# Three input projections (dk, dv, cqk) moved from fp32 matmuls to hi/lo split float32r matmuls, streamed in quarter slabs across ScalarE, VectorE and TensorE

A Trainium2 kernel in raw Bass, reviewed for correctness before it was run.

## The reference

~~~python
import math
import jax, jax.numpy as jnp
from jax import lax
import numpy as np
D_MODEL = 2048
BATCH = 1
SEQ = 256
DEPTH = 2
CHUNK = 64
D_MIX = D_MODEL
N_MIXERS = 4
GROUP_W = D_MIX // N_MIXERS
LRU_HEADS = 4
LRU_BLOCK = GROUP_W // LRU_HEADS
LRU_CONV = 4
LRU_C = 8.0
SCONV_W = 3
GLA_HEADS = 4
GLA_DK = GROUP_W // (2 * GLA_HEADS)
GLA_DV = GROUP_W // GLA_HEADS
GLA_RANK = 16
GLA_TAU = 16.0
ATT_HEADS = 4
ATT_HD = GROUP_W // ATT_HEADS
ATT_PREV_CHUNKS = 8
ATT_BAND = ATT_PREV_CHUNKS + 1
REL_CLIP = 256
N_GROUPS = 4
EXPERTS_PER_GROUP = 4
N_EXPERTS = N_GROUPS * EXPERTS_PER_GROUP
TOP_K = 2
D_EXPERT = D_MODEL // 4
LN_EPS = 1e-5
RMS_EPS = 1e-6
DN_ALPHA = (2 * DEPTH) ** 0.25
DN_BETA = (8 * DEPTH) ** -0.25
IN_SPLITS = (GROUP_W, GROUP_W,
             GROUP_W, GROUP_W, GROUP_W,
             GLA_HEADS * GLA_DK, GLA_HEADS * GLA_DK, GROUP_W, GROUP_W, GLA_RANK,
             GROUP_W, GROUP_W, GROUP_W)
D_IN = sum(IN_SPLITS)
SPLIT_POINTS = tuple(int(p) for p in np.cumsum(IN_SPLITS)[:-1])
kernel_name = 'hybrid_parallel_mixers_hier_moe_deepnorm'
def layer_norm(x, g, b):
    xf = x.astype(jnp.float32)
    mu = jnp.mean(xf, -1, keepdims=True)
    var = jnp.mean(jnp.square(xf - mu), -1, keepdims=True)
    return ((xf - mu) * lax.rsqrt(var + LN_EPS)).astype(x.dtype) * g + b
def causal_dwconv(x, w):
    k, c = w.shape
    return lax.conv_general_dilated(x, w[:, None, :].astype(x.dtype), window_strides=(1,),
                                    padding=[(k - 1, 0)],
                                    dimension_numbers=('NWC', 'WIO', 'NWC'),
                                    feature_group_count=c)
def rg_lru(u, w_a, b_a, w_x, b_x, lam):
    bn, s, _ = u.shape
    ub = u.reshape(bn, s, LRU_HEADS, LRU_BLOCK)
    r = jax.nn.sigmoid(jnp.einsum('bshi,hij->bshj', ub, w_a).reshape(bn, s, GROUP_W) + b_a)
    i = jax.nn.sigmoid(jnp.einsum('bshi,hij->bshj', ub, w_x).reshape(bn, s, GROUP_W) + b_x)
    log_a = (-LRU_C * r.astype(jnp.float32)) * jax.nn.softplus(-lam.astype(jnp.float32))
    a = jnp.exp(log_a)
    mult = jnp.sqrt(-jnp.expm1(2.0 * log_a))
    bterm = mult * (i * u).astype(jnp.float32)
    def combine(c1, c2):
        a1, b1 = c1
        a2, b2 = c2
        return a1 * a2, a2 * b1 + b2
    _, h = lax.associative_scan(combine, (a, bterm), axis=1)
    return h.astype(u.dtype)
def gla(q, k, v, g, a_lr, w_a2, b_a2, norm_w):
    f32 = jnp.float32
    bn, s, _ = q.shape
    nc = s // CHUNK
    q = q.reshape(bn, nc, CHUNK, GLA_HEADS, GLA_DK).astype(f32) * (GLA_DK ** -0.5)
    k = k.reshape(bn, nc, CHUNK, GLA_HEADS, GLA_DK).astype(f32)
    v = v.reshape(bn, nc, CHUNK, GLA_HEADS, GLA_DV).astype(f32)
    log_alpha = jax.nn.log_sigmoid((a_lr @ w_a2 + b_a2).astype(f32)) / GLA_TAU
    log_alpha = log_alpha.reshape(bn, nc, CHUNK, GLA_HEADS, GLA_DK)
    bcum = jnp.cumsum(log_alpha, axis=2)
    b_last = bcum[:, :, -1]
    q_dec = q * jnp.exp(bcum)
    k_inv = k * jnp.exp(-bcum)
    k_end = k * jnp.exp(b_last[:, :, None] - bcum)
    scores = jnp.einsum('bnthk,bnshk->bnhts', q_dec, k_inv)
    causal = jnp.tril(jnp.ones((CHUNK, CHUNK), dtype=bool))
    scores = jnp.where(causal, scores, 0.0)
    o_intra = jnp.einsum('bnhts,bnshv->bnthv', scores, v)
    chunk_kv = jnp.einsum('bnshk,bnshv->nbhkv', k_end, v)
    decay = jnp.exp(b_last).transpose(1, 0, 2, 3)
    def step(state, inp):
        d, kv = inp
        return state * d[..., None] + kv, state
    s0 = jnp.zeros((bn, GLA_HEADS, GLA_DK, GLA_DV), f32)
    _, prev = lax.scan(step, s0, (decay, chunk_kv))
    o_inter = jnp.einsum('bnthk,nbhkv->bnthv', q_dec, prev)
    o = o_intra + o_inter
    o = o * lax.rsqrt(jnp.mean(o * o, -1, keepdims=True) + RMS_EPS)
    o = o.reshape(bn, s, GROUP_W).astype(g.dtype) * norm_w
    return o * jax.nn.silu(g)
def chunk_local_attention(q, k, v, rel_bias):
    f32 = jnp.float32
    bn, s, _ = q.shape
    nc = s // CHUNK
    q = q.reshape(bn, nc, CHUNK, ATT_HEADS, ATT_HD)
    k = k.reshape(bn, nc, CHUNK, ATT_HEADS, ATT_HD)
    v = v.reshape(bn, nc, CHUNK, ATT_HEADS, ATT_HD)
    pad = ((0, 0), (ATT_PREV_CHUNKS, 0), (0, 0), (0, 0), (0, 0))
    kp = jnp.pad(k, pad)
    vp = jnp.pad(v, pad)
    band_idx = jnp.arange(nc)[:, None] + jnp.arange(ATT_BAND)[None, :]
    kb = kp[:, band_idx].reshape(bn, nc, ATT_BAND * CHUNK, ATT_HEADS, ATT_HD)
    vb = vp[:, band_idx].reshape(bn, nc, ATT_BAND * CHUNK, ATT_HEADS, ATT_HD)
    scores = jnp.einsum('bnqhd,bnkhd->bnhqk', q, kb).astype(f32) * (ATT_HD ** -0.5)
    qpos = jnp.arange(CHUNK)
    kpos = jnp.arange(ATT_BAND * CHUNK) - ATT_PREV_CHUNKS * CHUNK
    rel_idx = jnp.clip(qpos[:, None] - kpos[None, :], -REL_CLIP, REL_CLIP) + REL_CLIP
    bias = rel_bias[:, rel_idx].astype(f32)
    valid = (jnp.arange(nc)[:, None] - ATT_PREV_CHUNKS + jnp.arange(ATT_BAND)[None, :]) >= 0
    valid = jnp.repeat(valid, CHUNK, axis=1)
    scores = jnp.where(valid[None, :, None, None, :], scores + bias, -jnp.inf)
    p = jax.nn.softmax(scores, axis=-1).astype(v.dtype)
    o = jnp.einsum('bnhqk,bnkhd->bnqhd', p, vb)
    return o.reshape(bn, s, GROUP_W)
def hier_moe(x, w_rg, b_rg, w_re, b_re, w_gate, w_up, w_down):
    f32 = jnp.float32
    bn, s, d = x.shape
    xt = x.reshape(-1, d)
    g_prob = jax.nn.softmax((xt @ w_rg).astype(f32) + b_rg.astype(f32), axis=-1)
    g_val, g_idx = lax.top_k(g_prob, 1)
    e_logits = ((xt @ w_re).astype(f32) + b_re.astype(f32)).reshape(-1, N_GROUPS, EXPERTS_PER_GROUP)
    g_onehot = jax.nn.one_hot(g_idx[:, 0], N_GROUPS, dtype=f32)
    e_in_group = jnp.einsum('tg,tge->te', g_onehot, e_logits)
    e_val, e_loc = lax.top_k(e_in_group, TOP_K)
    e_w = jax.nn.softmax(e_val, axis=-1) * g_val
    e_idx = g_idx * EXPERTS_PER_GROUP + e_loc
    combine = jnp.sum(jax.nn.one_hot(e_idx, N_EXPERTS, dtype=f32) * e_w[..., None], axis=1)
    combine = combine.astype(x.dtype)
    out = jnp.zeros_like(xt)
    for e in range(N_EXPERTS):
        h = jax.nn.silu(xt @ w_gate[e]) * (xt @ w_up[e])
        out = out + combine[:, e:e + 1] * (h @ w_down[e])
    return out.reshape(bn, s, d)
def setup_inputs(seed: int = 0) -> dict:
    key = jax.random.key(seed)
    ks = jax.random.split(key, 32)
    f32 = jnp.float32
    L = DEPTH
    def nrm(k, shape, scale):
        return jax.random.normal(k, shape, f32) * scale
    a_c = jax.random.uniform(ks[9], (L, GROUP_W), f32, 0.9, 0.999)
    a_base = a_c ** (1.0 / LRU_C)
    lru_lam = jnp.log(a_base) - jnp.log1p(-a_base)
    return {
        'x': nrm(ks[0], (BATCH, SEQ, D_MODEL), 1.0),
        'ln0_g': 1.0 + nrm(ks[1], (D_MODEL,), 0.02),
        'ln0_b': nrm(ks[2], (D_MODEL,), 0.02),
        'w_in': nrm(ks[3], (L, D_MODEL, D_IN), D_MODEL ** -0.5),
        'conv_a_w': nrm(ks[4], (L, LRU_CONV, GROUP_W), LRU_CONV ** -0.5),
        'conv_a_b': nrm(ks[5], (L, GROUP_W), 0.02),
        'lru_wa': nrm(ks[6], (L, LRU_HEADS, LRU_BLOCK, LRU_BLOCK), LRU_BLOCK ** -0.5),
        'lru_ba': nrm(ks[7], (L, GROUP_W), 0.02),
        'lru_wx': nrm(ks[8], (L, LRU_HEADS, LRU_BLOCK, LRU_BLOCK), LRU_BLOCK ** -0.5),
        'lru_bx': nrm(ks[10], (L, GROUP_W), 0.02),
        'lru_lam': lru_lam,
        'conv_b_w': nrm(ks[11], (L, SCONV_W, GROUP_W), SCONV_W ** -0.5),
        'gla_wa2': nrm(ks[12], (L, GLA_RANK, GLA_HEADS * GLA_DK), GLA_RANK ** -0.5),
        'gla_ba2': nrm(ks[13], (L, GLA_HEADS * GLA_DK), 0.02),
        'gla_norm_w': 1.0 + nrm(ks[14], (L, GROUP_W), 0.02),
        'att_rel_bias': nrm(ks[15], (L, ATT_HEADS, 2 * REL_CLIP + 1), 0.1),
        'w_out': nrm(ks[16], (L, D_MIX, D_MODEL), DN_BETA * D_MIX ** -0.5),
        'ln1_g': 1.0 + nrm(ks[17], (L, D_MODEL), 0.02),
        'ln1_b': nrm(ks[18], (L, D_MODEL), 0.02),
        'w_rg': nrm(ks[19], (L, D_MODEL, N_GROUPS), D_MODEL ** -0.5),
        'b_rg': nrm(ks[20], (L, N_GROUPS), 0.01),
        'w_re': nrm(ks[21], (L, D_MODEL, N_EXPERTS), D_MODEL ** -0.5),
        'b_re': nrm(ks[22], (L, N_EXPERTS), 0.01),
        'w_gate': nrm(ks[23], (L, N_EXPERTS, D_MODEL, D_EXPERT), D_MODEL ** -0.5),
        'w_up': nrm(ks[24], (L, N_EXPERTS, D_MODEL, D_EXPERT), D_MODEL ** -0.5),
        'w_down': nrm(ks[25], (L, N_EXPERTS, D_EXPERT, D_MODEL), DN_BETA * D_EXPERT ** -0.5),
        'ln2_g': 1.0 + nrm(ks[26], (L, D_MODEL), 0.02),
        'ln2_b': nrm(ks[27], (L, D_MODEL), 0.02),
    }
def reference(x, ln0_g, ln0_b, w_in, conv_a_w, conv_a_b, lru_wa, lru_ba, lru_wx, lru_bx, lru_lam,
              conv_b_w, gla_wa2, gla_ba2, gla_norm_w, att_rel_bias, w_out, ln1_g, ln1_b,
              w_rg, b_rg, w_re, b_re, w_gate, w_up, w_down, ln2_g, ln2_b):
    h = layer_norm(x, ln0_g, ln0_b)
    for l in range(DEPTH):
        z = h @ w_in[l]
        (a_x, a_g, b_b, b_c, b_h, c_q, c_k, c_v, c_g, c_a, d_q, d_k, d_v) = jnp.split(z, SPLIT_POINTS, axis=-1)
        u = causal_dwconv(a_x, conv_a_w[l]) + conv_a_b[l]
        y_a = rg_lru(u, lru_wa[l], lru_ba[l], lru_wx[l], lru_bx[l], lru_lam[l]) * jax.nn.gelu(a_g)
        y_b = b_b * causal_dwconv(b_c * b_h, conv_b_w[l])
        y_c = gla(c_q, c_k, c_v, c_g, c_a, gla_wa2[l], gla_ba2[l], gla_norm_w[l])
        y_d = chunk_local_attention(d_q, d_k, d_v, att_rel_bias[l])
        mix = jnp.concatenate([y_a, y_b, y_c, y_d], axis=-1) @ w_out[l]
        h = layer_norm(DN_ALPHA * h + mix, ln1_g[l], ln1_b[l])
        ffn = hier_moe(h, w_rg[l], b_rg[l], w_re[l], b_re[l], w_gate[l], w_up[l], w_down[l])
        h = layer_norm(DN_ALPHA * h + ffn, ln2_g[l], ln2_b[l])
    return h
_drawn_inputs = setup_inputs
def setup_inputs(seed=0):
    import zlib
    import numpy as np
    out = dict(_drawn_inputs(seed))
    spreads = {}
    factors = {'conv_a_b': 3.297,
     'lru_ba': 64.0,
     'lru_bx': 59.693,
     'gla_wa2': 3.016,
     'gla_ba2': 8.0,
     'gla_norm_w': 8.0,
     'att_rel_bias': 8.0,
     'b_rg': 8.0,
     'b_re': 25.691}
    for name, (base, spread) in spreads.items():
        noise = np.random.default_rng([zlib.crc32(name.encode()), seed]).standard_normal(out[name].shape)
        drawn = base * np.exp(spread * noise) if base else spread * noise
        out[name] = __import__('jax').numpy.asarray(drawn.astype(out[name].dtype))
    for name, factor in factors.items():
        out[name] = (out[name] * factor).astype(out[name].dtype)
    return out
~~~

## The kernel before

This version passed the check below.

Parts that the change does not touch are left out, as marked.

~~~python
from contextlib import ExitStack
import numpy as np
import concourse.bass as bass
from concourse import mybir
F32 = mybir.dt.float32
F32R = mybir.dt.float32r
I32 = mybir.dt.int32
U32 = mybir.dt.uint32
ALU = mybir.AluOpType
ACT = mybir.ActivationFunctionType
AX = mybir.AxisListType
P = 128
BLK = 64
KB = 256
SLOTS = 3
HALVES = 2 * SLOTS
BIG = 3.0e38
NEG = -1.0e30
W_IN = [("dq", 4112), ("dk", 4624), ("dv", 5136), ("cqk", 2560), ("cv", 3072), ("cg", 3584),
        ("ax", 0), ("ag", 512), ("bc", 1536), ("bh", 2048), ("bb", 1024)]
C_A = 4096
RANK = 16
ROWS = {"conv_a_w": (0, 16), "conv_a_b": (16, 4), "lru_ba": (20, 4), "lru_bx": (24, 4), "lru_lam": (28, 4),
        "conv_b_w": (32, 12), "gla_ba2": (44, 2), "gla_norm_w": (46, 4)}
NROWS = 50
class Signal:
    def __init__(self, sem, per_layer):
        self.sem, self.per_layer = sem, per_layer
    def at(self, layer, k):
        return layer * self.per_layer + k
def trunk(nc, x, ln0_g, ln0_b, w_in, conv_a_w, conv_a_b, lru_wa, lru_ba, lru_wx, lru_bx, lru_lam, conv_b_w,
          gla_wa2, gla_ba2, gla_norm_w, att_rel_bias, w_out, ln1_g, ln1_b, w_rg, b_rg, w_re, b_re,
          w_gate, w_up, w_down, ln2_g, ln2_b, out):
    _, T, D = x.shape
    L, E = w_gate.shape[0], w_gate.shape[1]
    F = w_gate.shape[3]
    KD = D // P
    KF = F // P
    NT = T // P
    CH = 64
    NC = T // CH
    HEADS = 4
    G = w_rg.shape[2]
    NR = G + E
    S = 2 * T
    SP_ = S + BLK
    N_IN = len(W_IN)
    N_OUT = D // 512
    FIRST_E = N_IN + N_OUT
    PER_SLOT = (FIRST_E + 3 * E) // SLOTS
    assert (FIRST_E + 3 * E) % SLOTS == 0 and FIRST_E % SLOTS == 0 and T == 256 and D == 2048 and F == 512
    ALPHA = float((2 * L) ** 0.25)
    LN_EPS, RMS_EPS = 1e-5, 1e-6
    LRU_C, TAU = 8.0, 16.0
    ctx = ExitStack()
    with ctx:
        def sb(name, shape, dt=F32):
            return ctx.enter_context(nc.sbuf_tensor(name, shape, dt))
        def semaphore(name):
            return ctx.enter_context(nc.semaphore(name))
        def signal(name, per_layer):
            return Signal(semaphore(name), per_layer)
        def next_address():
            return (nc.sbuf_base + 31) // 32 * 32
        ring_at = next_address()
        ring = sb("ring", [P, SLOTS, KD * 512])
        h = sb("h", [P, NT, D])
        arena_at = next_address()
        arena = sb("arena", [P, 88 * KB])
        def part(name, shape, at):
            return nc.alloc_sbuf_tensor_at(name, shape, F32R, offset=at)
        def area(kib, words):
            return arena[:, kib * KB:kib * KB + words]
        def unit(kib):
            return area(kib, 1024)
        def blocks(ap, n):
            return ap.rearrange("p (b t) -> p b t", b=n)
        hT = area(0, KD * T).rearrange("p (k t) -> p k t", k=KD)
        mixT = area(16, KD * T).rearrange("p (k t) -> p k t", k=KD)
        a_qT, a_kT, a_v, a_H = unit(32), unit(36), unit(40), unit(44)
        a_P = blocks(area(48, HEADS * 384), HEADS)
        a_PT = blocks(area(54, HEADS * 384), HEADS)
        c_qk, c_v, c_g = unit(60), unit(64), unit(68)
        c_bcum, c_t1 = area(72, 512), area(74, 512)
        c_qd, c_ki, c_ke = area(76, 512), area(78, 512), area(80, 512)
        c_aT, c_wa2 = area(82, T), area(83, 256)
        c_wca = area(84, KD * 32).rearrange("p (k r) -> p k r", k=KD)
        c_keT = area(86, 512).rearrange("p (t c) -> p t c", t=NT)
        c_scT = blocks(unit(32), 8)
        c_state = area(36, 3 * 256).rearrange("p (n b v) -> p n b v", n=3, b=2)
        c_sq, c_rs = unit(44), unit(48)
        r_x, r_g, r_u, r_r, r_i = unit(52), unit(56), unit(60), unit(40), unit(76)
        r_w = area(80, 1024).rearrange("p (m h j) -> p m h j", m=2, h=HEADS)
        r_t = unit(32)
        b_c, b_h, b_cv, b_p = unit(64), unit(68), unit(72), unit(36)
        ring_lo = part("ring_lo", [P, SLOTS, KD, 512], ring_at)
        mix_lo = part("mix_lo", [P, KD, T], arena_at + 16 * 1024)
        mix_hi = part("mix_hi", [P, KD, T], arena_at + 36 * 1024)
        w_hi = [part("w_hi_0", [P, 8, 512], arena_at), part("w_hi_1", [P, 8, 512], arena_at + 56 * 1024)]
        xgT = area(0, KD * SP_).rearrange("p (k s) -> p k s", k=KD)
        yT = area(36, KD * SP_).rearrange("p (k s) -> p k s", k=KD)
        ySort = area(0, 4 * D).rearrange("p (b n) -> p b n", b=4)
        hot = area(36, 2 * S).rearrange("p (t s) -> p t s", t=NT)
        hotw = area(40, 2 * S).rearrange("p (t s) -> p t s", t=NT)
        xe = area(72, KD * BLK).rearrange("p (k s) -> p k s", k=KD)
        hmid, sgate = area(76, 256), area(77, 256)
        hmT = area(82, 2 * P).rearrange("p (q n) -> p q n", q=2)
        yraw = area(83, 1024)
        pw = area(78, 4 * T).rearrange("p (b t) -> p b t", b=4)
        gb = area(56, 2 * D).rearrange("p (m n) -> p m n", m=2)
        par_rows = area(32, P)
        ident, ones, before, anti = sb("ident", [P, P]), sb("ones", [P, P]), sb("before", [P, P]), sb("anti", [P, P])
        causal = sb("causal", [P, P])
        lo_row, hi_row = sb("lo_row", [1, P]), sb("hi_row", [1, P])
# ... lines 115 to 131 left out
        def small(at, shape):
            n = int(np.prod(shape))
            ap = arena[:, 48 * KB + at:48 * KB + at + n]
            if len(shape) == 2:
                return ap.rearrange("p (a b) -> p a b", b=shape[1])
            return ap.rearrange("p (a b c) -> p a b c", b=shape[1], c=shape[2])
# ... lines 138 to 143 left out
        M = small(192, (3, NT, 16))
# ... lines 145 to 149 left out
        ps = ctx.enter_context(nc.psum_tensor("ps", [P, 8, 512], F32))
        def banks(b, n):
            return ps[:, b:b + n, :].rearrange("p b n -> p (b n)")
        def slab(slot):
            return ring[:, slot, :].rearrange("p (k n) -> p k n", k=KD)
        def slab_down(slot):
            return ring[:, slot, :].rearrange("p (k n) -> p k n", k=KF)
        slab_loaded = [[semaphore(f"slab_loaded_{s}{i}") for i in range(2)] for s in range(SLOTS)]
        half_used = semaphore("half_used")
        x_loaded = [semaphore(f"x_loaded_{t}") for t in range(NT)]
        par_loaded, lnc_loaded, lnc0_loaded = semaphore("par_loaded"), semaphore("lnc_loaded"), semaphore("lnc0_loaded")
        small_loaded = signal("small_loaded", 16 * 6)
        pads_ready = semaphore("pads_ready")
        router_loaded = signal("router_loaded", 16 * 4)
        lru_loaded = signal("lru_loaded", 16 * 2)
        gb0_loaded = semaphore("gb0_loaded")
        gb1_loaded, gb2_loaded = signal("gb1_loaded", 32), signal("gb2_loaded", 32)
        stored = semaphore("stored")
        consts = semaphore("consts")
        par_T, par_ready = semaphore("par_T"), semaphore("par_ready")
        sp_in, sp_exp, cs_ready = semaphore("sp_in"), semaphore("sp_exp"), semaphore("cs_ready")
        var_ready, std_ready, xn_ready = (semaphore(n) for n in ("var_ready", "std_ready", "xn_ready"))
        xnT_done, hT_act, hT_dve = (semaphore(n) for n in ("xnT_done", "hT_act", "hT_dve"))
        h_ready = semaphore("h_ready")
        acc_full = signal("acc_full", 2 * (N_IN + N_OUT))
        z_evac = signal("z_evac", 2 * (N_IN - 1))
        res_add = signal("res_add", 2 * N_OUT)
        att_scores, att_max, att_exp, att_prob = (signal(n, 1) for n in ("att_scores", "att_max", "att_exp", "att_prob"))
        att_pT, att_pTs, att_o, att_done = (signal(n, 1) for n in ("att_pT", "att_pTs", "att_o", "att_done"))
        ca_done, ca_evac, la_done, la_abs, la_ln, bc_ready = (
            signal(n, 1) for n in ("ca_done", "ca_evac", "la_done", "la_abs", "la_ln", "bc_ready"))
        exps_ready, qk_ready, bl_ready, dec_ready = (signal(n, 1) for n in ("exps_ready", "qk_ready", "bl_ready", "dec_ready"))
        ke_T, ke_evac, gsc_done, gsc_evac = (signal(n, 1) for n in ("ke_T", "ke_evac", "gsc_done", "gsc_evac"))
        kv_done, state_ready, go_done, sq_ready, ms_done, ms_sqrt, gla_done = (
            signal(n, 1) for n in ("kv_done", "state_ready", "go_done", "sq_ready", "ms_done", "ms_sqrt", "gla_done"))
        u_ready, gates_done, sig_ready, at_ready, om_ready, mult_ready, lru_done, gates_free = (
            signal(n, 1) for n in ("u_ready", "gates_done", "sig_ready", "at_ready", "om_ready", "mult_ready",
                                   "lru_done", "gates_free"))
        mixb_ready = signal("mixb_ready", 2)
        mix_rounded, mix_split = signal("mix_rounded", 2), signal("mix_split", 2)
        w_rounded, w_split, w_used = (signal(n, 2 * N_OUT) for n in ("w_rounded", "w_split", "w_used"))
        lgp_done, lgp_ready = signal("lgp_done", 1), signal("lgp_ready", 1)
        fold_ready = semaphore("fold_ready")
        logits_done, ex_in, ex_ready, m_ready, ranks_done, tab_ready, hot_ready = (
            signal(n, 1) for n in ("logits_done", "ex_in", "ex_ready", "m_ready", "ranks_done", "tab_ready", "hot_ready"))
        pwT_done, pw_ready = (signal(n, 1) for n in ("pwT_done", "pw_ready"))
        cur_ready = semaphore("cur_ready")
        gath_done = signal("gath_done", KD)
        gath_act, gath_dve = signal("gath_act", KD // 2), signal("gath_dve", KD // 2)
        xe_ready, gu_done, sg_ready, hm_ready, hmT_done, hmT_ready, y_done, yraw_ready, yt_done, y_evac = (
            semaphore(n) for n in ("xe_ready", "gu_done", "sg_ready", "hm_ready", "hmT_done", "hmT_ready", "y_done",
                                   "yraw_ready", "yt_done", "y_evac"))
        yS_done = signal("yS_done", 16)
        yS_act, yS_dve = signal("yS_act", 8), signal("yS_dve", 8)
        sc_done, ffn_add = signal("sc_done", 2 * N_OUT), signal("ffn_add", 2 * N_OUT)
        block = ctx.enter_context(nc.Block())
        def expert_row(eng, row, e):
            hi = {0: S, 1: T // BLK, 2: 4096}[row]
            return eng.value_load(tabi[0:1, row, bass.ds(e, 1)], min_val=1 if row == 1 else 0, max_val=hi)
        def bank_order(head):
            return (head % 2) * 2 + head // 2
        def block_start(first, j):
            return nc.s_assert_within(first + j * BLK, 0, S, skip_runtime_bounds_check_because=
                                      "a block starts at or before its expert's last slot")
        @block.sync
        def _(sp_eng):
            eng = sp_eng
            def load(l, slab_index, slot, halves):
                eng.wait_ge(half_used, l * (2 * (FIRST_E + 3 * E)) + (2 * slab_index + 2))
                for i, (dst, src) in enumerate(halves):
                    eng.dma_start(dst, src()).then_inc(slab_loaded[slot][i], 16)
            for t in range(NT):
                eng.dma_start(h[:, t, :], x[0, t * P:t * P + P, :]).then_inc(x_loaded[t], 16)
            with eng.Fori(0, L) as l:
                for s, (_, c0) in enumerate(W_IN):
                    src = w_in[bass.ds(l, 1), :, c0:c0 + 512].rearrange("o (p k) n -> p (o k) n", k=KD)
                    eng.wait_ge(half_used, l * (2 * (FIRST_E + 3 * E)) + max(2 * s + 2, 4))
                    for i in (1, 0):
                        eng.dma_start(slab(s % SLOTS)[:, 8 * i:8 * i + 8, :], src[:, 8 * i:8 * i + 8, :]
                                      ).then_inc(slab_loaded[s % SLOTS][i], 16)
                for c in range(N_OUT):
                    s = N_IN + c
                    src = w_out[bass.ds(l, 1), :, c * 512:c * 512 + 512].rearrange("o (k p) n -> p (o k) n", p=P)
                    eng.wait_ge(half_used, l * (2 * (FIRST_E + 3 * E)) + (2 * s + 2))
                    for i in (1, 0):
                        eng.dma_start(slab(s % SLOTS)[:, 8 * i:8 * i + 8, :], src[:, 8 * i:8 * i + 8, :]
                                      ).then_inc(slab_loaded[s % SLOTS][i], 16)
                def load_expert(e, first):
                    before_it = l * (2 * (FIRST_E + 3 * E)) + 2 * (FIRST_E + 3 * e)
                    for i in range(2):
                        eng.wait_ge(half_used, before_it + (4 if first else 2 * i + 2))
                        for m, w in enumerate((w_gate, w_up)):
                            src = w.rearrange("l e d f -> (l e) d f")[bass.ds(l * E + e, 1)].rearrange(
                                "o (p k) n -> p (o k) n", k=KD)
                            eng.dma_start(slab(m)[:, 8 * i:8 * i + 8, :], src[:, 8 * i:8 * i + 8, :]
                                          ).then_inc(slab_loaded[m][i], 16)
                    src = w_down.rearrange("l e f d -> (l e) f d")[bass.ds(l * E + e, 1)].rearrange(
                        "o (k p) n -> p (o k) n", p=P)
# ... lines 248 to 300 left out
        def _(eng):
# ... lines 302 to 319 left out
            for c in range(0, 8, 2):
                eng.wait_ge(xnT_done, c + 1)
                for k in (2 * c, 2 * c + 1):
                    last = eng.activation(hT[:, k, :], ps[:, c, (k % 2) * T:(k % 2) * T + T], ACT.Identity,
                                          bias=lnc[:, 0, 1, k:k + 1], scale=lnc[:, 0, 0, k:k + 1])
                last.then_inc(hT_act, 1)
            vectors = []
            for l in range(L):
                vectors += [(ln1_g[l], ln1_b[l]), (ln2_g[l], ln2_b[l])]
            for n, pair in enumerate(vectors):
                for m, v in enumerate(pair):
                    eng.dma_start(lnc[:, n + 1, m, :], v.rearrange("(p k) -> p k", k=KD)).then_inc(lnc_loaded, 16)
            eng.wait_ge(sp_in, 1)
            eng.activation(sp[:, 1, :], sp[:, 1, :], ACT.Exp).then_inc(sp_exp, 1)
            with eng.Fori(0, L) as l:
                eng.wait_ge(h_ready, (2 * l + 1) * NT)
                rb = att_rel_bias[bass.ds(l, 1)]
                src = bass.AP(tensor=rb.tensor, offset=rb.offset + P + 1,
                              ap=[[1, P], [att_rel_bias.shape[2], HEADS], [1, T]])
                eng.dma_start(blocks(a_H, HEADS), src).then_inc(small_loaded.sem, 16)
                eng.wait_ge(pads_ready, l + 1)
                for c in range(4):
                    eng.dma_start(c_wa2[32 * c:32 * c + RANK, :], gla_wa2[bass.ds(l, 1)].rearrange("o r c -> (o r) c")
                                  ).then_inc(small_loaded.sem, 16)
                eng.dma_start(c_wca[:, :, 0:RANK], w_in[bass.ds(l, 1), :, C_A:C_A + RANK].rearrange("o (p k) n -> p (o k) n", k=KD)
                              ).then_inc(small_loaded.sem, 16)
                dest = {"dq": a_qT, "dk": a_kT, "dv": a_v, "cqk": c_qk, "cv": c_v, "cg": c_g, "ax": r_x, "ag": r_g,
                        "bc": b_c, "bh": b_h}
                def evacuate(s, func=ACT.Copy, scale=1.0):
                    d = dest[W_IN[s][0]]
                    for i in range(2):
                        eng.wait_ge(acc_full.sem, acc_full.at(l, 2 * s + i + 1))
                        eng.activation(d[:, i * 512:i * 512 + 512], ps[:, i, :], func, scale=scale
                                       ).then_inc(z_evac.sem, 1)
                evacuate(0, scale=float(P) ** -0.5)
                evacuate(1)
                evacuate(2)
                evacuate(3)
                eng.wait_ge(att_max.sem, att_max.at(l, 1))
                for hd in range(HEADS):
                    eng.activation(a_P[:, hd, 0:P], ps[:, 2 + hd, 0:P], ACT.Exp, bias=nmax[:, 0, hd:hd + 1],
                                   accum_out=rsum[:, 0, hd:hd + 1])
                    last = eng.activation(a_P[:, hd, P:384], ps[:, 2 + hd, P:384], ACT.Exp, bias=nmax[:, 1, hd:hd + 1],
                                          accum_out=rsum[:, 1, hd:hd + 1])
                last.then_inc(att_exp.sem, 1)
                evacuate(4)
                eng.wait_ge(att_pT.sem, att_pT.at(l, 1))
                eng.activation(a_PT, ps[:, 2:6, 0:384], ACT.Copy).then_inc(att_pTs.sem, 1)
                eng.wait_ge(ca_done.sem, ca_done.at(l, 1))
                eng.activation(c_aT, ps[:, 6, 0:T], ACT.Copy).then_inc(ca_evac.sem, 1)
                evacuate(5, ACT.Silu)
                eng.wait_ge(att_o.sem, att_o.at(l, 1))
                eng.activation(mixT[:, 12:16, :].rearrange("p k t -> p (k t)"), banks(6, 2), ACT.Copy
                               ).then_inc(att_done.sem, 1)
                eng.wait_ge(la_abs.sem, la_abs.at(l, 1))
                eng.activation(c_t1, c_t1, ACT.Exp)
# ... lines 376 to 381 left out
                eng.activation(blast[:], c_bcum.rearrange("p (n c) -> p n c", c=CH)[:, :, CH - 1], ACT.Exp,
                               scale=1.0 / TAU).then_inc(exps_ready.sem, 1)
                evacuate(6)
                eng.wait_ge(ke_T.sem, ke_T.at(l, 1))
                eng.activation(c_keT.rearrange("p t c -> p (t c)"), ps[:, 3, :], ACT.Copy).then_inc(ke_evac.sem, 1)
                evacuate(7, ACT.Gelu_apprx_tanh)
                eng.wait_ge(go_done.sem, go_done.at(l, 1))
                eng.activation(c_sq, banks(4, 2), ACT.Square).then_inc(sq_ready.sem, 1)
                for m, w in enumerate((lru_wa, lru_wx)):
                    eng.dma_start(r_w[:, m, :, :], w[bass.ds(l, 1)].rearrange("o h i j -> i (o h) j")
                                  ).then_inc(lru_loaded.sem, 16)
# ... lines 393 to 418 left out
                def round_w(c, i):
                    s = N_IN + c
                    eng.wait_ge(slab_loaded[s % SLOTS][i], 16 * (l * PER_SLOT + s // SLOTS + 1))
                    eng.activation(w_hi[i][:], slab(s % SLOTS)[:, 8 * i:8 * i + 8, :], ACT.Copy).then_inc(w_rounded.sem, 1)
                eng.wait_ge(lru_done.sem, lru_done.at(l, 1))
                eng.activation(mix_hi[:, 0:4, :], mixT[:, 0:4, :], ACT.Copy)
                eng.activation(mix_hi[:, 8:16, :], mixT[:, 8:16, :], ACT.Copy).then_inc(mix_rounded.sem, 1)
                round_w(0, 1)
                eng.wait_ge(mixb_ready.sem, mixb_ready.at(l, 2))
                eng.activation(mix_hi[:, 4:8, :], mixT[:, 4:8, :], ACT.Copy).then_inc(mix_rounded.sem, 1)
                round_w(0, 0)
                eng.dma_start(wr[:, :, 0:G], w_rg[bass.ds(l, 1)].rearrange("o (p k) g -> p (o k) g", k=KD)
# ... lines 431 to 443 left out
                eng.wait_ge(lgp_done.sem, lgp_done.at(l, 1))
                eng.activation(lgp, ps[:, 0, 0:T], ACT.Copy).then_inc(lgp_ready.sem, 1)
                eng.wait_ge(ex_in.sem, ex_in.at(l, 1))
                eng.activation(ex, ex, ACT.Exp).then_inc(ex_ready.sem, 1)
# ... lines 448 to 452 left out
                eng.wait_ge(pwT_done.sem, pwT_done.at(l, 1))
                eng.activation(pw.rearrange("p b t -> p (b t)"), banks(6, 2), ACT.Copy).then_inc(pw_ready.sem, 1)
                with eng.Fori(0, E) as e:
                    first, n, g0 = expert_row(eng, 0, e), expert_row(eng, 1, e), expert_row(eng, 2, e)
                    with eng.Fori(0, n) as j:
# ... lines 458 to 462 left out
                        eng.wait_ge(y_done, g0 + j + 1)
                        eng.activation(yraw, banks(2, 2), ACT.Copy).then_inc(yraw_ready, 1)
                        eng.wait_ge(yt_done, g0 + j + 1)
                        eng.wait_ge(h_ready, (2 * l + 2) * NT)
# ... lines 467 to 480 left out
        def _(eng):
# ... lines 482 to 492 left out
            eng.transpose(ps[:, 0, 0:L * NROWS], par_rows[0:L * NROWS, :], ident[0:L * NROWS, 0:L * NROWS]
                          ).then_inc(par_T, 1)
            eng.drain().then_inc(half_used, HALVES)
            eng.wait_ge(par_ready, 1)
            turn(0)
            def project(l, s, token_major):
                slot = s % SLOTS
                w = slab(slot)
                n_load = l * PER_SLOT + s // SLOTS + 1
                eng.wait_ge(slab_loaded[slot][0], 16 * n_load)
                eng.wait_ge(slab_loaded[slot][1], 16 * n_load)
                for i in range(2):
                    if s >= 1:
                        eng.wait_ge(z_evac.sem, z_evac.at(l, 2 * (s - 1) + i + 1))
                    if token_major:
                        for k in range(KD):
                            last = eng.matmul(ps[:, i, :], hT[:, k, i * P:i * P + P], w[:, k, :],
                                              start=(k == 0), stop=(k == KD - 1))
                    else:
                        for b in (2 * i, 2 * i + 1):
                            for k in range(KD):
                                last = eng.matmul(ps[:, i, (b % 2) * T:(b % 2) * T + T], w[:, k, b * P:b * P + P],
                                                  hT[:, k, :], start=(k == 0), stop=(k == KD - 1))
                    last.then_inc(acc_full.sem, 1)
                return last
            def release():
                eng.drain().then_inc(half_used, 2)
            with eng.Fori(0, L) as l:
                eng.wait_ge(hT_act, (2 * l + 1) * 4)
                eng.wait_ge(hT_dve, (2 * l + 1) * 4)
                for s in range(4):
                    project(l, s, W_IN[s][0] == "dv")
                    release()
                eng.wait_ge(small_loaded.sem, small_loaded.at(l, 96))
                eng.wait_ge(z_evac.sem, z_evac.at(l, 4))
                qT, kT, band = blocks(a_qT, 4), blocks(a_kT, 4), blocks(a_H, 4)
                for hd in range(HEADS):
                    for t in range(NT):
                        for sbk in range(t + 1):
                            o = ps[:, 2 + hd, (t + sbk) * P:(t + sbk) * P + P]
                            eng.matmul(o, qT[:, hd, t * P:t * P + P], kT[:, hd, sbk * P:sbk * P + P], start=True, stop=False)
                            last = eng.matmul(o, band[:, hd, (t - sbk) * P:(t - sbk) * P + P], anti[:],
                                              start=False, stop=(sbk < t))
                            if sbk == t:
                                last = eng.matmul(o, lo_row[:], hi_row[:], start=False, stop=True)
                last.then_inc(att_scores.sem, 1)
                project(l, 4, True)
                release()
                eng.wait_ge(att_prob.sem, att_prob.at(l, 1))
                for hd in range(HEADS):
                    for c in range(3):
                        last = eng.transpose(ps[:, 2 + hd, c * P:c * P + P], a_P[:, hd, c * P:c * P + P], ident[:])
                last.then_inc(att_pT.sem, 1)
                for k in range(KD):
                    c = 32 * (k % 4)
                    last = eng.matmul(ps[c:c + 32, 6, 0:T], c_wca[:, k, :], hT[:, k, :], start=(k < 4), stop=(k >= KD - 4),
                                      tile_position=(0, c))
                last.then_inc(ca_done.sem, 1)
                project(l, 5, False)
                release()
                eng.wait_ge(att_pTs.sem, att_pTs.at(l, 1))
                eng.wait_ge(ca_evac.sem, ca_evac.at(l, 1))
                eng.wait_ge(z_evac.sem, z_evac.at(l, 6))
                v = blocks(a_v, NT)
                for hd in range(HEADS):
                    o = ps[:, 6 + hd // 2, (hd % 2) * T:(hd % 2) * T + T]
                    eng.matmul(o, v[:, 0, hd * P:hd * P + P], a_PT[:, hd, 0:T], start=True, stop=False)
                    last = eng.matmul(o[:, P:T], v[:, 1, hd * P:hd * P + P], a_PT[:, hd, T:384], start=False, stop=True)
                last.then_inc(att_o.sem, 1)
                for b in range(2):
# ... lines 563 to 630 left out
                for c in range(N_OUT):
                    s = N_IN + c
                    for n, i in enumerate((1, 0)):
# ... lines 634 to 636 left out
                        for t in range(NT):
# ... lines 638 to 644 left out
                            if n == 1:
                                last.then_inc(acc_full.sem, 1)
                        eng.drain().then_inc(w_used.sem, 1)
                        eng.drain().then_inc(half_used, 1)
                turn(2 * l + 1)
                eng.wait_ge(router_loaded.sem, router_loaded.at(l, 64))
                eng.wait_ge(hT_act, (2 * l + 2) * 4)
                eng.wait_ge(hT_dve, (2 * l + 2) * 4)
                for k in range(KD):
                    c = 32 * (k % 4)
# ... lines 655 to 667 left out
                eng.matmul(ps[:, 1, 32:48], ones[:], M[:, 2, 0, :], start=True, stop=False)
                eng.matmul(ps[:, 1, 32:48], ones[:], M[:, 2, 1, :], start=False, stop=True).then_inc(ranks_done.sem, 1)
                eng.wait_ge(hot_ready.sem, hot_ready.at(l, 1))
                for k in range(KD):
# ... lines 672 to 686 left out
                def expert_block(g, e, last_block):
                    n_load = l * PER_SLOT + FIRST_E // SLOTS + e + 1
                    eng.wait_ge(xe_ready, g + 1)
                    for i in range(2):
                        eng.wait_ge(slab_loaded[0][i], 16 * n_load)
                        eng.wait_ge(slab_loaded[1][i], 16 * n_load)
                        for k in range(8 * i, 8 * i + 8):
                            for c in range(2):
# ... lines 695 to 706 left out
                    for f in range(KF):
                        if f % 2 == 0:
                            eng.wait_ge(slab_loaded[2][f // 2], 16 * n_load)
                        for ch in range(4):
                            r0 = 64 * (ch % 2)
# ... lines 712 to 751 left out
        def _(eng):
# ... lines 753 to 756 left out
            def norm(n, gb, vectors_there=None):
# ... lines 758 to 765 left out
                for t in range(NT):
                    ts(h[:, t, :], h[:, t, :], mv[:, t, 0:1], rstd[:, t, 1:2], ALU.subtract, ALU.mult).then_inc(xn_ready, 1)
                if vectors_there:
                    eng.wait_ge(*vectors_there)
                for c in range(1, 8, 2):
                    eng.wait_ge(xnT_done, n * 8 + c + 1)
                    for k in (2 * c, 2 * c + 1):
                        g_, b_ = gb[:, 0, k:k + 1], gb[:, 1, k:k + 1]
                        last = ts(hT[:, k, :], ps[:, c, (k % 2) * T:(k % 2) * T + T], g_, b_, ALU.mult, ALU.add)
                    last.then_inc(hT_dve, 1)
            def affine_h(gb_loaded, value):
                eng.wait_ge(gb_loaded, value)
# ... lines 778 to 812 left out
            tt(s3, s3, s1, ALU.mult)
            eng.drain()
            eng.scalar_tensor_tensor(s3, s3, 2.0, s0, ALU.mult, ALU.add)
            eng.drain()
            ts(cs[:], s3, LRU_C, None, ALU.mult)
            ts(csn[:], s3, -LRU_C, None, ALU.mult).then_inc(cs_ready, 1)
            eng.wait_ge(consts, 1)
            eng.tensor_reduce(fold[:], ident[:].rearrange("p (c n) -> p n c", c=4), AX.X, ALU.add).then_inc(fold_ready, 1)
            eng.wait_ge(lnc_loaded, 16 * 4 * L)
            eng.drain()
            with eng.Fori(0, L) as l:
                eng.memset(c_wa2, 0.0)
                eng.memset(c_wca[:, :, RANK:32], 0.0).then_inc(pads_ready, 1)
                eng.wait_ge(hT_act, (2 * l + 1) * 4)
                eng.tensor_copy(cur[:], par[:, bass.ds(l, 1), :].rearrange("p o r -> p (o r)"))
                eng.tensor_copy(cur_cs[:, 0, :], cs[:, bass.ds(l, 1), :].rearrange("p o r -> p (o r)"))
                eng.tensor_copy(cur_cs[:, 1, :], csn[:, bass.ds(l, 1), :].rearrange("p o r -> p (o r)"))
                eng.tensor_copy(cur_ln[:], lnc[:, bass.ds(2 * l + 1, 2), :, :]).then_inc(cur_ready, 1)
                eng.wait_ge(att_scores.sem, att_scores.at(l, 1))
                eng.tensor_reduce(nmax[:, 0, :], ps[:, 2:6, 0:P], AX.X, ALU.max, negate=True)
                eng.tensor_reduce(nmax[:, 1, :], ps[:, 2:6, P:384], AX.X, ALU.max, negate=True).then_inc(att_max.sem, 1)
                eng.wait_ge(att_exp.sem, att_exp.at(l, 1))
                eng.reciprocal(rsum[:], rsum[:])
                eng.drain()
                for hd in range(HEADS):
                    ts(a_P[:, hd, 0:P], a_P[:, hd, 0:P], rsum[:, 0, hd:hd + 1], None, ALU.mult)
                    last = ts(a_P[:, hd, P:384], a_P[:, hd, P:384], rsum[:, 1, hd:hd + 1], None, ALU.mult)
                last.then_inc(att_prob.sem, 1)
                eng.wait_ge(la_done.sem, la_done.at(l, 1))
                for b in range(2):
                    ts(c_bcum[:, b * T:b * T + T], ps[:, 2, b * T:b * T + T], column(l, "gla_ba2", b), None, ALU.add)
                eng.drain()
                eng.scalar_tensor_tensor(c_t1, c_bcum, -1.0, c_bcum, ALU.mult, ALU.min).then_inc(la_abs.sem, 1)
                eng.wait_ge(la_ln.sem, la_ln.at(l, 1))
                eng.scalar_tensor_tensor(c_t1, c_bcum, 0.0, c_t1, ALU.min, ALU.subtract)
                eng.drain()
                for i in range(8):
# ... lines 850 to 853 left out
                tt(c_t1.rearrange("p (n c) -> p n c", c=CH), bc3[:, :, CH - 1:CH].to_broadcast([P, 8, CH]), bc3,
                   ALU.subtract).then_inc(bc_ready.sem, 1)
                eng.wait_ge(exps_ready.sem, exps_ready.at(l, 1))
                eng.scalar_tensor_tensor(c_qd, c_qk[:, 0:512], 0.125, c_qd, ALU.mult, ALU.mult)
                tt(c_ki, c_ki, c_qk[:, 512:1024], ALU.mult)
                tt(c_ke, c_ke, c_qk[:, 512:1024], ALU.mult).then_inc(qk_ready.sem, 1)
                eng.drain()
                eng.wait_ge(z_evac.sem, z_evac.at(l, 14))
                u, xin = blocks(r_u, 4), blocks(r_x, 4)
                for b in range(4):
                    ts(u[:, b, :], xin[:, b, :], column(l, "conv_a_w", 12 + b), column(l, "conv_a_b", b), ALU.mult, ALU.add)
# ... lines 865 to 910 left out
                eng.scalar_tensor_tensor(r_t, r_t, 2.0, r_x, ALU.mult, ALU.mult).then_inc(om_ready.sem, 1)
                eng.wait_ge(z_evac.sem, z_evac.at(l, 20))
                tt(b_p, b_c, b_h, ALU.mult)
                eng.drain()
# ... lines 915 to 931 left out
                def rest_of_w(c, n, i):
                    s = N_IN + c
                    eng.wait_ge(w_rounded.sem, w_rounded.at(l, 2 * c + n + 1))
                    tt(ring_lo[:, s % SLOTS, 8 * i:8 * i + 8, :], slab(s % SLOTS)[:, 8 * i:8 * i + 8, :],
                       w_hi[i][:].bitcast(F32), ALU.subtract).then_inc(w_split.sem, 1)
                eng.wait_ge(mix_rounded.sem, mix_rounded.at(l, 1))
                tt(mix_lo[:, 0:4, :], mixT[:, 0:4, :], mix_hi[:, 0:4, :].bitcast(F32), ALU.subtract)
# ... lines 939 to 941 left out
                for i in range(2):
                    eng.wait_ge(acc_full.sem, acc_full.at(l, 21 + i))
                    tt(mixT[:, 4 + 2 * i:6 + 2 * i, :].rearrange("p k t -> p (k t)"), b_cv[:, i * 512:i * 512 + 512],
                       ps[:, i, :], ALU.mult).then_inc(mixb_ready.sem, 1)
# ... lines 946 to 950 left out
                for c in range(N_OUT):
                    if c + 1 < N_OUT:
                        rest_of_w(c + 1, 0, 1)
                    for t in range(NT):
                        eng.wait_ge(acc_full.sem, acc_full.at(l, 2 * (N_IN + c) + t + 1))
                        sl = h[:, t, c * 512:c * 512 + 512]
                        eng.scalar_tensor_tensor(sl, sl, ALPHA, ps[:, 2 + 2 * (c % 2) + t, :], ALU.mult, ALU.add
# ... lines 958 to 990 left out
                first_of(oh[:, 1], eg, emax[:, 1])
                tt(ex[:, :, 4:5], emax[:, 1], emax[:, 0], ALU.subtract).then_inc(ex_in.sem, 1)
                for i in range(2):
                    for g in range(G):
# ... lines 995 to 1075 left out
_INS = ['x', 'ln0_g', 'ln0_b', 'w_in', 'conv_a_w', 'conv_a_b', 'lru_wa', 'lru_ba', 'lru_wx', 'lru_bx', 'lru_lam',
        'conv_b_w', 'gla_wa2', 'gla_ba2', 'gla_norm_w', 'att_rel_bias', 'w_out', 'ln1_g', 'ln1_b', 'w_rg', 'b_rg',
        'w_re', 'b_re', 'w_gate', 'w_up', 'w_down', 'ln2_g', 'ln2_b']
def kernel(**inputs):
# ... lines 1080 to 1085 left out
    for name in _INS:
        a = _np.ascontiguousarray(inputs[name])
        arrays[f"in_{name}_dram"] = a
        args.append(nc.dram_tensor(f"in_{name}_dram", a.shape, _mybir.dt.from_np(a.dtype), kind="ExternalInput").ap())
    args.append(nc.dram_tensor("out_0_dram", inputs["x"].shape, _mybir.dt.float32, kind="ExternalOutput").ap())
# ... lines 1091 to 1094 left out
~~~

## The change

The projections in `SPLIT = (1, 2, 3)` are computed as three float32r products (hi·hi, hi·lo, lo·hi) instead of slow fp32 matmuls, as the output projection already does. ScalarE rounds `hT` and each quarter slab into `hT_hi` and two alternating `wq_hi` buffers, VectorE writes the remainders into `hT_lo` and in place into the ring, and TensorE accumulates quarter by quarter. Each projection's accumulators get their own PSUM banks through `split_banks`, so every quarter can feed all output blocks before its buffer is released. Counts on `acc_full`, `z_evac` and `half_used` stay as they were, so later stages need no edits.

~~~diff
--- before.py
+++ after.py
@@ -18,8 +18,9 @@
 NEG = -1.0e30
 W_IN = [("dq", 4112), ("dk", 4624), ("dv", 5136), ("cqk", 2560), ("cv", 3072), ("cg", 3584),
         ("ax", 0), ("ag", 512), ("bc", 1536), ("bh", 2048), ("bb", 1024)]
 C_A = 4096
+SPLIT = (1, 2, 3)
 RANK = 16
 ROWS = {"conv_a_w": (0, 16), "conv_a_b": (16, 4), "lru_ba": (20, 4), "lru_bx": (24, 4), "lru_lam": (28, 4),
         "conv_b_w": (32, 12), "gla_ba2": (44, 2), "gla_norm_w": (46, 4)}
 NROWS = 50
@@ -92,8 +93,11 @@
         r_x, r_g, r_u, r_r, r_i = unit(52), unit(56), unit(60), unit(40), unit(76)
         r_w = area(80, 1024).rearrange("p (m h j) -> p m h j", m=2, h=HEADS)
         r_t = unit(32)
         b_c, b_h, b_cv, b_p = unit(64), unit(68), unit(72), unit(36)
+        hT_lo = part("hT_lo", [P, KD, T], arena_at + 16 * 1024)
+        hT_hi = part("hT_hi", [P, KD, T], arena_at + 48 * 1024)
+        wq_hi = [part(f"wq_hi_{i}", [P, 4, 512], arena_at + (64 + 8 * i) * 1024) for i in range(2)]
         ring_lo = part("ring_lo", [P, SLOTS, KD, 512], ring_at)
         mix_lo = part("mix_lo", [P, KD, T], arena_at + 16 * 1024)
         mix_hi = part("mix_hi", [P, KD, T], arena_at + 36 * 1024)
         w_hi = [part("w_hi_0", [P, 8, 512], arena_at), part("w_hi_1", [P, 8, 512], arena_at + 56 * 1024)]
@@ -185,8 +189,10 @@
         u_ready, gates_done, sig_ready, at_ready, om_ready, mult_ready, lru_done, gates_free = (
             signal(n, 1) for n in ("u_ready", "gates_done", "sig_ready", "at_ready", "om_ready", "mult_ready",
                                    "lru_done", "gates_free"))
         mixb_ready = signal("mixb_ready", 2)
+        hT_rounded, hT_split = signal("hT_rounded", 1), signal("hT_split", 1)
+        wq_rounded, wq_split, wq_used = (signal(n, 4 * len(SPLIT)) for n in ("wq_rounded", "wq_split", "wq_used"))
         mix_rounded, mix_split = signal("mix_rounded", 2), signal("mix_split", 2)
         w_rounded, w_split, w_used = (signal(n, 2 * N_OUT) for n in ("w_rounded", "w_split", "w_used"))
         lgp_done, lgp_ready = signal("lgp_done", 1), signal("lgp_ready", 1)
         fold_ready = semaphore("fold_ready")
@@ -205,8 +211,13 @@
         block = ctx.enter_context(nc.Block())
         def expert_row(eng, row, e):
             hi = {0: S, 1: T // BLK, 2: 4096}[row]
             return eng.value_load(tabi[0:1, row, bass.ds(e, 1)], min_val=1 if row == 1 else 0, max_val=hi)
+        def quarter(u):
+            k0 = (8, 12, 0, 4)[u % 4]
+            return SPLIT[u // 4], k0, k0 // 8
+        def split_banks(s):
+            return {1: (2, 3, 4, 5), 2: (0, 1), 3: (6, 7, 0, 1)}[s]
         def bank_order(head):
             return (head % 2) * 2 + head // 2
         def block_start(first, j):
             return nc.s_assert_within(first + j * BLK, 0, S, skip_runtime_bounds_check_because=
@@ -350,12 +361,34 @@
                     for i in range(2):
                         eng.wait_ge(acc_full.sem, acc_full.at(l, 2 * s + i + 1))
                         eng.activation(d[:, i * 512:i * 512 + 512], ps[:, i, :], func, scale=scale
                                        ).then_inc(z_evac.sem, 1)
+                def evacuate_blocks(s):
+                    d, b = dest[W_IN[s][0]], split_banks(s)
+                    for i in range(2):
+                        eng.wait_ge(acc_full.sem, acc_full.at(l, 2 * s + i + 1))
+                        eng.activation(blocks(d[:, i * 512:i * 512 + 512], 2), ps[:, b[2 * i]:b[2 * i] + 2, 0:T], ACT.Copy
+                                       ).then_inc(z_evac.sem, 1)
+                def round_quarter(u):
+                    s, k0, i = quarter(u)
+                    if u >= 2:
+                        eng.wait_ge(wq_used.sem, wq_used.at(l, u - 1))
+                    eng.wait_ge(slab_loaded[s % SLOTS][i], 16 * (l * PER_SLOT + s // SLOTS + 1))
+                    eng.activation(wq_hi[u % 2][:], slab(s % SLOTS)[:, k0:k0 + 4, :], ACT.Copy).then_inc(wq_rounded.sem, 1)
+                eng.wait_ge(hT_dve, (2 * l + 1) * 4)
+                eng.activation(hT_hi[:], hT, ACT.Copy).then_inc(hT_rounded.sem, 1)
+                round_quarter(0)
+                round_quarter(1)
                 evacuate(0, scale=float(P) ** -0.5)
-                evacuate(1)
+                for u in range(2, 5):
+                    round_quarter(u)
+                evacuate_blocks(1)
+                for u in range(5, 9):
+                    round_quarter(u)
                 evacuate(2)
-                evacuate(3)
+                for u in range(9, 12):
+                    round_quarter(u)
+                evacuate_blocks(3)
                 eng.wait_ge(att_max.sem, att_max.at(l, 1))
                 for hd in range(HEADS):
                     eng.activation(a_P[:, hd, 0:P], ps[:, 2 + hd, 0:P], ACT.Exp, bias=nmax[:, 0, hd:hd + 1],
                                    accum_out=rsum[:, 0, hd:hd + 1])
@@ -519,11 +552,34 @@
                 eng.drain().then_inc(half_used, 2)
             with eng.Fori(0, L) as l:
                 eng.wait_ge(hT_act, (2 * l + 1) * 4)
                 eng.wait_ge(hT_dve, (2 * l + 1) * 4)
-                for s in range(4):
-                    project(l, s, W_IN[s][0] == "dv")
-                    release()
+                project(l, 0, False)
+                release()
+                eng.wait_ge(hT_split.sem, hT_split.at(l, 1))
+                for u in range(4 * len(SPLIT)):
+                    s, k0, half = quarter(u)
+                    b = split_banks(s)
+                    if s == 2 and u % 4 == 0:
+                        eng.wait_ge(z_evac.sem, z_evac.at(l, 2))
+                    eng.wait_ge(wq_split.sem, wq_split.at(l, u + 1))
+                    for o in range(len(b)):
+                        if s == 3 and u % 4 == 0 and o == 2:
+                            eng.wait_ge(z_evac.sem, z_evac.at(l, 6))
+                        for k in range(k0, k0 + 4):
+                            hi, lo = wq_hi[u % 2][:, k % 4, :], ring_lo[:, s % SLOTS, k, :]
+                            for j, (x_, w_) in enumerate(((hT_hi, hi), (hT_hi, lo), (hT_lo, hi))):
+                                first, last_k = k == 8 and j == 0, k == 7 and j == 2
+                                if s == 2:
+                                    last = eng.matmul(ps[:, b[o], :], x_[:, k, o * P:o * P + P], w_, start=first, stop=last_k)
+                                else:
+                                    last = eng.matmul(ps[:, b[o], 0:T], w_[:, o * P:o * P + P], x_[:, k, :],
+                                                      start=first, stop=last_k)
+                        if u % 4 == 3 and (s == 2 or o % 2 == 1):
+                            last.then_inc(acc_full.sem, 1)
+                    eng.drain().then_inc(wq_used.sem, 1)
+                    if u % 2 == 1:
+                        eng.drain().then_inc(half_used, 1)
                 eng.wait_ge(small_loaded.sem, small_loaded.at(l, 96))
                 eng.wait_ge(z_evac.sem, z_evac.at(l, 4))
                 qT, kT, band = blocks(a_qT, 4), blocks(a_kT, 4), blocks(a_H, 4)
                 for hd in range(HEADS):
@@ -827,8 +883,15 @@
                 eng.tensor_copy(cur[:], par[:, bass.ds(l, 1), :].rearrange("p o r -> p (o r)"))
                 eng.tensor_copy(cur_cs[:, 0, :], cs[:, bass.ds(l, 1), :].rearrange("p o r -> p (o r)"))
                 eng.tensor_copy(cur_cs[:, 1, :], csn[:, bass.ds(l, 1), :].rearrange("p o r -> p (o r)"))
                 eng.tensor_copy(cur_ln[:], lnc[:, bass.ds(2 * l + 1, 2), :, :]).then_inc(cur_ready, 1)
+                eng.wait_ge(hT_rounded.sem, hT_rounded.at(l, 1))
+                tt(hT_lo[:], hT, hT_hi[:].bitcast(F32), ALU.subtract).then_inc(hT_split.sem, 1)
+                for u in range(4 * len(SPLIT)):
+                    s, k0, i = quarter(u)
+                    eng.wait_ge(wq_rounded.sem, wq_rounded.at(l, u + 1))
+                    tt(ring_lo[:, s % SLOTS, k0:k0 + 4, :], slab(s % SLOTS)[:, k0:k0 + 4, :],
+                       wq_hi[u % 2][:].bitcast(F32), ALU.subtract).then_inc(wq_split.sem, 1)
                 eng.wait_ge(att_scores.sem, att_scores.at(l, 1))
                 eng.tensor_reduce(nmax[:, 0, :], ps[:, 2:6, 0:P], AX.X, ALU.max, negate=True)
                 eng.tensor_reduce(nmax[:, 1, :], ps[:, 2:6, P:384], AX.X, ALU.max, negate=True).then_inc(att_max.sem, 1)
                 eng.wait_ge(att_exp.sem, att_exp.at(l, 1))
~~~

## The check

The check is the build for the chip, then a run in the instruction-level simulator with its race detector on. The run must end, and the outputs must be finite and agree with the reference within bounds. The ways it can end:

A. it passes
B. a data race: two accesses to the same memory (SBUF, PSUM or DRAM) that nothing orders, a PSUM bank conflict among them
C. a semaphore race: a wait that different increments can meet, or an increment or clear that is not ordered with a wait and can change what the wait sees
D. deadlock or hang: instructions wait on each other for ever, whether the build finds the cycle, the simulator stops, or the run times out
E. NaN or inf turns up in an output or on the way
F. wrong values: finite, but they differ from the reference by more than the check allows
G. a read of memory that was never written or still holds another tile's data, or an access out of bounds
H. the build refuses the kernel: no space, an operand or instruction that the hardware rules do not allow, or a check of the builder such as low-precision accumulation
I. the chip stops the program with an error

## The review, before the run

**PSUM banks, the riskiest part.** Before the change, half `i` of a projection lived in bank `i`, and `evacuate` freed bank `i` with its own `z_evac` increment. `project` still relies on this with `eng.wait_ge(z_evac.sem, z_evac.at(l, 2 * (s - 1) + i + 1))`.

Slab 3 now uses `3: (6, 7, 0, 1)`. `evacuate_blocks(3)` reads banks 6 and 7 for `i=0` (`z_evac` 7). It reads banks 0 and 1 together for `i=1` (`z_evac` 8).

The next user is `project(l, 4, True)`. With `i=0` it waits only for 2·3+0+1 = 7, then writes `ps[:, 0, :]` with `start=True`. Count 7 proves only that banks 6 and 7 were read. The ScalarE read of bank 0 belongs to increment 8.

Other TensorE waits between slab 3 and that write do not help:
- `small_loaded` covers DMAs queued before the split work.
- `z_evac.at(l, 4)` is an older count.
- `slab_loaded[1]` for slab 4 follows `half_used` 10, which is slab 1's release.
- The score matmuls signal VectorE but wait on nothing from ScalarE later than `z_evac.at(l, 4)`.

So a TensorE write and a ScalarE read of bank 0 have no ordering edge. The score matmuls probably give ScalarE enough time, so values would likely be right, but time is not an edge. The Trainium skill's PSUM page treats two engines in one bank and quadrant as a collision, to be guarded by semaphore per bank.

**Other bank reuse.**
- Slab 1 in banks 2–5 follows the `hT_act` and `hT_dve` waits, so the norm's transposes have been read. The scores reuse these banks after `z_evac` 4. Safe.
- Slab 2 in banks 0 and 1 waits for `z_evac` 2. Slab 3 waits for 6 before `o == 2`. Safe.
- Bank 6 for `c_aT` follows `z_evac` 8 inside `project(4)`. Safe.

**Second doubt.** `eng.activation(hT_hi[:], hT, ACT.Copy)` reads `hT` blocks that ScalarE itself wrote. ScalarE waits on `hT_dve` but neither drains nor waits on its own `hT_act`. VectorE code puts drains between dependent operations, so this same-engine read is also suspect.

**Arena overlap.**
- `hT_lo` (16–32 KiB) lies under `mixT`, whose first write follows `att_o`. Safe.
- `hT_hi` (48–64) overlaps `c_qk` (60–64). The first `c_qk` write can run while TensorE finishes `o=2,3` of quarter 11. That quarter reads k 4–7 (52–56 KiB), and k 12–15 were consumed in quarter 9. Safe.
- `wq_hi` (64–80) and `hT_hi` overlap `gb` (56–72). ScalarE first waits for `h_ready`, which the affine step raises. Safe.
- `c_wa2` and `c_wca` (83–86) and `a_H` (44–48) are untouched.

**Counts.**
- `acc_full`: two increments for each split slab, at odd `o`, or at each `o` for slab 2. The total is unchanged.
- `half_used`: one per two quarters, two per slab. Slab 4's load needs 6+2+2 = 10 and gets it.
- `wq_used`: quarter u waits for u−1, which releases the buffer used by u−2. Twelve per layer matches `4 * len(SPLIT)`.

**Deadlock.** ScalarE rounds quarter 8 before `evacuate(2)`, which needs quarter 7. TensorE's wait for `z_evac` 6 in quarter 8 is therefore met before quarter 9 is rounded. Quarter 10 needs `wq_used` 9, which follows. No cycle.

**In-place ring split.** DMA, ScalarE read, VectorE overwrite, TensorE read and reload are chained through `slab_loaded`, `wq_rounded`, `wq_split` and `half_used`. Safe.

**Shapes and numerics.** Start occurs at k=8, j=0 and stop at k=7, j=2, once per bank. `k % 4` matches the quarter-aligned buffer. Only lo·lo is dropped, as in the existing output projection.

**Least trust:** the unchanged wait in `project` for slab 4, half 0, against `evacuate_blocks(3)`, half 1.

Chances: A 14%, B 77%, C 2%, D 2%, E 1%, F 2%, G 1%, H 1%, I 0%.

Forecast: B.

## The result

The version failed with a data race.

~~~text
PsumBankConflict: PSUM bank conflict (core 0): PE WRITE(ps) and the earlier Activation READ(ps) both use PSUM bank 0, partitions 0-31, and nothing orders them: the earlier instruction is Activation instruction #65 and engine PE is only synchronized with Activation instructions through #64. Two engines may not access one 2048-byte PSUM bank within the same 32-partition quadrant at the same time, reads included and whether or not their bytes overlap (here partitions 0-127 on Activation and 0-127 on PE): the bank is one single-ported RAM per partition and the hardware does not arbitrate. On trn2 the NEFF runs to completion and NRT reports TRAINIUM_NC_ERROR_TYPE_PSUM_COLLISION (NRT_EXEC_COMPLETED_WITH_ERR, code 1004), a colliding read can return corrupted data and a colliding Activation or DVE write is mostly dropped; measured for every pairing of a PE write, an Activation read or write and a DVE read or write in one block, clean across quadrants and across banks. Order the two with a semaphore wait, or put them on different banks. (neuron-cc's scheduler fences such pairs, in a pass concourse does not run; Tile serializes the accesses to each PSUM bank.)
Prior Instruction I-584 : ACT Activation wait:S[acc_full]>=R[Activation_tmp_581] out=[dt.float32@arena_set+15872:[[22528, 128], [1, 512]]] in=[dt.float32@ps_set:[[4096, 128], [512, 2], [1, 256]], 0, 1, 0] func=ActivationFunctionType.Copy  update:S[z_evac]++1
Current Instruction I-1699 :  PE Matmult wait:S[z_evac]>=R[PE_tmp_1696] out=[dt.float32@ps_set:[[4096, 128], [1, 512]]] in=[dt.float32@ring_set+8192:[[24576, 128], [1, 512]], dt.float32@arena_set:[[22528, 128], [1, 128]]] start_tensor_calc=True stop_tensor_calc=False tile_size=(128, 128) tile_position=(0, 0) 
~~~

## The repair

A later version passed the same check. Against the failing version:

~~~diff
--- before.py
+++ after.py
@@ -368,18 +368,19 @@
                         eng.wait_ge(acc_full.sem, acc_full.at(l, 2 * s + i + 1))
                         eng.activation(blocks(d[:, i * 512:i * 512 + 512], 2), ps[:, b[2 * i]:b[2 * i] + 2, 0:T], ACT.Copy
                                        ).then_inc(z_evac.sem, 1)
                 def round_quarter(u):
                     s, k0, i = quarter(u)
                     if u >= 2:
                         eng.wait_ge(wq_used.sem, wq_used.at(l, u - 1))
                     eng.wait_ge(slab_loaded[s % SLOTS][i], 16 * (l * PER_SLOT + s // SLOTS + 1))
                     eng.activation(wq_hi[u % 2][:], slab(s % SLOTS)[:, k0:k0 + 4, :], ACT.Copy).then_inc(wq_rounded.sem, 1)
+                eng.drain()
                 eng.wait_ge(hT_dve, (2 * l + 1) * 4)
                 eng.activation(hT_hi[:], hT, ACT.Copy).then_inc(hT_rounded.sem, 1)
                 round_quarter(0)
                 round_quarter(1)
                 evacuate(0, scale=float(P) ** -0.5)
                 for u in range(2, 5):
                     round_quarter(u)
                 evacuate_blocks(1)
                 for u in range(5, 9):
@@ -586,18 +587,19 @@
                     for t in range(NT):
                         for sbk in range(t + 1):
                             o = ps[:, 2 + hd, (t + sbk) * P:(t + sbk) * P + P]
                             eng.matmul(o, qT[:, hd, t * P:t * P + P], kT[:, hd, sbk * P:sbk * P + P], start=True, stop=False)
                             last = eng.matmul(o, band[:, hd, (t - sbk) * P:(t - sbk) * P + P], anti[:],
                                               start=False, stop=(sbk < t))
                             if sbk == t:
                                 last = eng.matmul(o, lo_row[:], hi_row[:], start=False, stop=True)
                 last.then_inc(att_scores.sem, 1)
+                eng.wait_ge(z_evac.sem, z_evac.at(l, 8))
                 project(l, 4, True)
                 release()
                 eng.wait_ge(att_prob.sem, att_prob.at(l, 1))
                 for hd in range(HEADS):
                     for c in range(3):
                         last = eng.transpose(ps[:, 2 + hd, c * P:c * P + P], a_P[:, hd, c * P:c * P + P], ident[:])
                 last.then_inc(att_pT.sem, 1)
                 for k in range(KD):
                     c = 32 * (k % 4)
~~~

## Which parts matter

Each of these was run through the same check:

- only the part of the repair at lines 377 to 377 (from `eng.wait_ge(hT_dve, (2 * l + 1) * 4)`) of the failing version: failed with a data race, as before
- only the part of the repair at lines 595 to 595 (from `project(l, 4, True)`) of the failing version: failed with a data race ("RaceCondition: Single-core race (core 0) / READ(arena) without proper synchronization with prior op WRITE(arena) which is Activation instruction #246, but this READ is only synchronized with Activation instructions through #245. / Prior Instruction I-957 : ACT Activation wait:S[xnT_done]>=R[Activation_tmp_954] out=[dt.float32@arena_set:[[22528, 128], [1, 256]]] in=[dt.float32@ps_set:[[4096, 128], [1, 256]], dt.float32@cur_ln_set+48:[[64, 128], [1, 1]], dt.float32@cur_ln_set+32:[[64, 128], [1, 1]], 0] func=ActivationFunctionType.Identity ")

## Why

The fault is a wait in `project` that the change left alone although the bank assignment behind it moved. Before the change, projection `s` put half `i` in bank `i`, and `evacuate` read bank `i` and raised `z_evac` to 2s+i+1. `project` relies on that pairing: before writing `ps[:, i, :]` it does `eng.wait_ge(z_evac.sem, z_evac.at(l, 2 * (s - 1) + i + 1))`.

The change gives slab 3 the banks `3: (6, 7, 0, 1)`. `evacuate_blocks(3)` reads banks 6 and 7 with `i=0`, which makes the count 7 within the layer. It reads banks 0 and 1 with `i=1`, which makes it 8. `project(l, 4, True)` with `i=0` still waits for 2·3+0+1 = 7 and then writes bank 0. Count 7 now says nothing about slab 3's read of bank 0, and no other wait on TensorE in between covers the second read.

The message matches this instruction by instruction:
- The prior instruction reads `ps_set:[[4096, 128], [512, 2], [1, 256]]` from offset 0, which is 256 columns of banks 0 and 1.
- It writes `arena_set+15872`. That is 62·256, the second half of `c_qk = unit(60)`, so it is `evacuate_blocks(3)` with `i=1`.
- The current instruction reads `ring_set+8192`, which is ring slot 1 (4 % 3) at k=0, together with `arena_set` at offset 0, which is `hT` at k=0. It writes all 512 columns of bank 0, so it is the first matmul of slab 4, half 0.
- TensorE is synchronized through Activation #64 and the read is #65, the very next one. This fits a wait for 7 where 8 was needed.

There is a second, independent race. `eng.activation(hT_hi[:], hT, ACT.Copy)` reads all of `hT`, half of which ScalarE itself wrote in the norm. Of the two signals raised for `hT`, ScalarE is shown waiting only for `hT_dve`, VectorE's half; no wait for `hT_act` and no drain is shown ahead of the copy. Without that drain, the run with only the `z_evac` wait reports a read of `arena` against an ScalarE write of `arena_set` offset 0, which is `hT` at k=0. The write's operands `cur_ln_set+32` and `+48` are the second gain and bias pair of `cur_ln`, the ln2 pair. The norm that wrote it is therefore the one at the end of a layer, and `hT` is next read at the top of the following trip.

The printed message does not name the reader. VectorE and TensorE both wait for `hT_act`, and the drain before the `hT_hi` copy removes the report, so that copy is the reader.

`eng.wait_ge(z_evac.sem, z_evac.at(l, 8))` cures the bank conflict. Slab 4's matmuls then write bank 0 only after the second evacuation has completed. It cannot deadlock, because `evacuate_blocks(3)` needs nothing from slab 4's projection or the scores. Standing after the score matmuls, it leaves those free to overlap the evacuation.

`eng.drain()` cures the other race by emptying ScalarE before it reads its own writes. Neither line merely silences the checker. Each answers its own race: the drain alone still failed as before, the wait alone exposed the `hT` race, and both together passed.

The evidence does not settle why the copy was not reported ahead of the bank conflict in the full failing version. Some ordering before the first trip may lie in lines left out.

## On a chip

Potentially yes: the Trainium skill's PSUM page says a TensorE write overlapping a ScalarE read in one bank and quadrant raises `PSUM_COLLISION` and can return wrong data, and the tool message says the same. The score matmuls between the two accesses may often hide it, which nothing shown measures. For the `hT` read, the Trainium skill's VectorE page measured stale same-engine reads between consecutive instructions without a semaphore, gone on VectorE with one instruction in between, but not this distance between write and read on ScalarE.

## The review in hindsight

The review was right, in letter and in place. The deciding step was to ask what the unchanged wait still proves: "Count 7 proves only that banks 6 and 7 were read." It then went through TensorE's other waits (`small_loaded`, `z_evac.at(l, 4)`, `slab_loaded[1]`, the score matmuls) and found none that covered the second evacuation. It also refused to count elapsed time as an edge.

Its second doubt, that ScalarE reads `hT` blocks it wrote without a drain or a wait on `hT_act`, was confirmed by the run with only the `z_evac` wait. The review named the missing drain and the missing `hT_act` wait, cited VectorE's drains in support, and left the point at "also suspect". With parts of ScalarE's code left out ahead of the copy, that caution was fair. A further ground it could have cited is that TensorE and VectorE both wait for `hT_act` while for ScalarE no such wait is shown.

## What to carry to other kernels

When a change moves data to other PSUM banks but keeps the semaphore counts, work out again, for every unchanged wait, which bank each count now stands for. Equal totals do not keep the meaning of an intermediate count. When an engine gains a new read of a buffer it partly wrote itself, check that it drains or waits on its own completion, not only on the other engine's half. After one race is found, look for the next, because a failing run may report only one of them, as here.
